# A change to a kernel

A Trainium2 kernel in raw Bass. Each change is traced through the code before it is run; then its result is given, and at the end why.

## The inputs

From the reference program:

~~~python
D_MODEL = 1024
BATCH = 1
SEQ = 512
DEPTH = 1
D_MIX = D_MODEL
DA_HEADS = 4
DA_HEAD_DIM = 64
DA_VAL_DIM = 2 * DA_HEAD_DIM
DA_QK = DA_HEADS * 2 * DA_HEAD_DIM
DA_WIDTH = DA_HEADS * DA_VAL_DIM
ML_HEADS = 4
ML_HEAD_DIM = (D_MIX - DA_WIDTH) // ML_HEADS
ML_WIDTH = ML_HEADS * ML_HEAD_DIM
ML_CONV = 4
ML_CHUNK = 64
IN_SPLITS = (DA_QK, DA_QK, DA_WIDTH, ML_WIDTH, ML_WIDTH, ML_WIDTH, ML_WIDTH, ML_HEADS, ML_HEADS)
N_IN = sum(IN_SPLITS)
MEM_LEN = 256
X_HEADS = 4
X_HEAD_DIM = D_MODEL // X_HEADS
N_GROUPS = 4
EXPERTS_PER_GROUP = 8
N_EXPERTS = N_GROUPS * EXPERTS_PER_GROUP
TOP_K = 2
D_EXPERT = 512
MOE_BLOCK = 128
Q_BLOCK = 128
ROPE_THETA = 10000.0
EPS = 1e-6
DEPTH_2 = 2
D_CONV = 512
CONV_WIDTH = 31
N_HEADS = 8
D_HEAD_OUT = 64
D_ATTN = N_HEADS * D_HEAD_OUT
D_MIX_2 = D_CONV + D_ATTN
Q_LORA = 256
KV_LORA = 128
N_IDX_HEADS = 8
D_IDX = 64
TOPK_MAX = 256
N_BUCKETS = 32
MAX_DISTANCE = 128
D_IN_PROJ = sum(SPLIT_SIZES)
_drawn_inputs = setup_inputs
def setup_inputs(seed=0):
    out = dict(first_inputs(seed))
    for name, value in second_inputs(seed + 1).items():
        if name != "x":
            out[name + "_2"] = value
    return out
def setup_inputs(seed=0):
    import zlib
    import numpy as np
    out = dict(_drawn_inputs(seed))
    spreads = {}
    factors = {'ml_conv_b': 3.072,
     'ml_norm_g': 3.132,
     'norm_x_g': 4.985,
     'norm_mem_g': 5.74,
     'b_router_group': 11.576,
     'b_router_expert': 5.286,
     'conv_b_2': 3.305,
     'conv_ln_b_2': 4.816,
     'q_norm_g_2': 3.356}
    for name, (base, spread) in spreads.items():
        noise = np.random.default_rng([zlib.crc32(name.encode()), seed]).standard_normal(out[name].shape)
        drawn = base * np.exp(spread * noise) if base else spread * noise
        out[name] = jnp.asarray(drawn.astype(out[name].dtype))
    for name, factor in factors.items():
        out[name] = (out[name] * factor).astype(out[name].dtype)
    return out
~~~

## The kernel

This version passes the check below. Parts that the changes do not touch are left out, as marked.

~~~python
import math
from contextlib import ExitStack
import numpy as np
import concourse.bass as bass
from concourse import mybir
F32 = mybir.dt.float32
U32 = mybir.dt.uint32
ALU = mybir.AluOpType
ACT = mybir.ActivationFunctionType
AX = mybir.AxisListType
T = 512
D = 1024
EPS = 1e-6
BIG = -1.0e30
TAKEN = -3.0e38
SLOTS = 5
NE = 32
CAP = 512
BLK = 64
NX = 15
NFREE = 53000
def layout(fields):
    at, n = {}, 0
    for name, w in fields:
        at[name] = (n, w)
# ... lines 26 to 45 left out
        self.at = {}
        self.plan = None
    def step(self, *name):
        self.value += self.by
        if name:
            assert name not in self.at, name
            self.at[name] = self.value
        return self.sem, self.by
    def done(self, *name):
        return self.sem, (1 if self.plan is None else self.plan[name])
    def last(self):
        return self.sem, self.value
    def again(self):
        self.plan, self.at, self.value = self.at, {}, 0
# ... lines 60 to 63 left out
    def wait_ge(self, sem, value):
        if self.seen.get(sem.name, 0) < value:
            self.seen[sem.name] = value
            self.e.wait_ge(sem, value)
class Dry:
    def same(self, *a, **k):
        return self
    wait_ge = then_inc = dma_start = indirect_dma_start = matmul = transpose = activation = copy = same
    tensor_copy = tensor_tensor = tensor_scalar = scalar_tensor_tensor = tensor_reduce = same
    tensor_tensor_scan = tensor_tensor_reduce = reciprocal = memset = max = max_index = match_replace = same
class Banks:
# ... lines 75 to 77 left out
    def again(self):
        self.full = [None] * 8
        self.of = {}
        self.turn = {}
    def take(self, pe, count, *name, among=range(8)):
        turn = self.turn.get(among, 0)
# ... lines 84 to 94 stand in the diff
    def __init__(self, views, counts):
        self.views = views
        self.counts = counts
# ... lines 98 to 105 left out
    def hold(self, eng, name, count, end):
# ... lines 107 to 110 left out
        self.ends[s] = [(count, end)]
        self.slot[name] = s
        return s
    def load(self, sp, name, src, shape, count, end):
        s = self.hold(sp, name, count, end)
        sp.e.dma_start(self.views[s](*shape), src).then_inc(*self.counts[s].step(*name))
    def at(self, name, *shape):
        return self.views[self.slot[name]](*shape)
# ... lines 119 to 126 left out
def product(pe, o, pairs, first=True, last=True):
    for j, (l, r) in enumerate(pairs):
        i = pe.e.matmul(o, l, r, start=first and j == 0, stop=last and j == len(pairs) - 1)
    return i
def build(nc, a, out):
    with ExitStack() as ctx:
# ... lines 133 to 135 left out
        def view(at, *shape):
            n = 1
            for s in shape:
                n *= s
            assert at + n <= NFREE, (at, shape)
            v = arena[:, at:at + n]
            if len(shape) == 2:
                v = v.rearrange("p (a b) -> p a b", a=shape[0])
            elif len(shape) == 3:
                v = v.rearrange("p (a b c) -> p a b c", a=shape[0], b=shape[1])
            return v
        counts = []
        def count(name, by=1):
# ... lines 149 to 151 left out
        k.view = view
        k.h3_d = nc.dram_tensor("h3_rows", [T, D], F32).ap()
        k.y_d = nc.dram_tensor("y_rows", [2 * T, D], F32).ap()
        k.tab_d = nc.dram_tensor("slot_rows", [(NE + 1) * CAP, 1], U32).ap()
# ... lines 156 to 159 left out
        k.bg_in, k.gain_in, k.gfin_in, k.wr_in = (count(n, 16) for n in ("bg_in", "gain_in", "gfin_in", "wr_in"))
# ... lines 161 to 164 left out
        k.y_in = [count(f"y_in{t}", 16) for t in range(4)]
        k.o_out = count("o_out", 16)
        k.over = {n: ctx.enter_context(nc.semaphore("over_" + n))
                  for n in ("idx", "gather", "w1", "w3", "w2", "pe", "act", "dve", "y")}
        k.banks = Banks([ctx.enter_context(nc.psum_tensor(f"bank{i}", [128, 512], F32))[:, :] for i in range(8)])
# ... lines 170 to 173 left out
        def C(name, lo=0, hi=None):
            at, w = C_AT[name]
            return cst[:, at + lo:at + (w if hi is None else hi)]
        def P(name, lo=0, hi=None):
            at, w = P_AT[name]
            return prm[:, at + lo:at + (w if hi is None else hi)]
        k.C, k.P = C, P
        k.ident = C("ident")
        k.GG = [view(c_at + C_AT["cos"][0] + l * 1024, 1024) for l in range(2)]
        x_at = p_at + P_N
        k.X = view(x_at, 4, 1024)
# ... lines 185 to 188 left out
        base = ht_at + 4136
        slots = [i * 4096 for i in range(SLOTS)] + [base + 5876, base + 9972, ht_at, base + 14068]
# ... lines 191 to 193 left out
        def small(n):
            at = used[0]
            used[0] += n
            return view(at, n)
# ... lines 198 to 217 left out
def memory(k, view, small, base, ht_at):
# ... lines 219 to 270 left out
    at = [base]
# ... lines 272 to 276 left out
    k.W12 = next_(2, 4)
    k.IDX = next_(32).bitcast(U32)
    k.IDY = next_(32).bitcast(U32)
    k.XE = next_(16).bitcast(U32)
    k.XR = next_(16).bitcast(U32)
    k.XT_ = next_(1).bitcast(U32)
    k.IXR = next_(2).bitcast(U32)
    k.IXF = next_(2)
    k.IXY = next_(2).bitcast(U32)
    moe_at = at[0]
    k.xg = [next_(1024) for j in range(2)]
    k.xt = [next_(8, BLK) for j in range(2)]
    k.hs = [next_(512) for j in range(2)]
    k.ht = [next_(4, BLK) for j in range(2)]
    k.yb = [next_(512) for j in range(2)]
    assert at[0] <= base + 5876
    k.OHS = view(base + 2304, 8, 128)
    at[0] = base + 17140
# ... lines 295 to 297 left out
    at[0] = base + 18164
# ... lines 299 to 307 left out
    k.DSTU, k.SIDU = next_(8).bitcast(U32), next_(8).bitcast(U32)
    k.CN, k.NB, k.NT, k.CU = next_(32), next_(32), next_(32), next_(32)
    k.xe, k.xb = next_(16), next_(16)
# ... lines 311 to 327 stand in the diff
    k.jk = view(q, 1024)
    k.KV = view(q + 1024, 512)
    k.KVT = view(q + 1536, 4, 128)
# ... lines 331 to 340 left out
    k.tmp.append(view(q + 8888, 512))
# ... lines 342 to 344 left out
    k.ps = [small(8) for t in range(4)]
    k.n_ss = [small(1) for t in range(4)]
    k.c_ss = [small(2) for t in range(4)]
    k.var = small(4)
def live(tick, n, pace, depth):
    for s in range(min(n - 1, tick // pace), -1, -1):
        if tick - pace * s <= depth:
            yield s, tick - pace * s
# ... lines 353 to 356 left out
def sp_ada(k, sp, l, part, n):
    lo = part * 1024 + n * 512
# ... lines 359 to 363 left out
def sp_first(k, sp):
    P, R = k.pe, k.ring
    for t in range(4):
        sp.e.dma_start(k.X[:, t, :], k.a["x"][t * 128:(t + 1) * 128, :]).then_inc(*k.x_in[t].step("x"))
    w_in = rows(k.a["w_in"], 8, 3592)
    for g, (lo, hi) in enumerate(W_IN):
# ... lines 370 to 387 left out
    first = R.slot[("w_xo", 0)]
# ... lines 389 to 420 left out
def pe_features(k, pe, tag, xn, nt, among=range(8)):
# ... lines 422 to 440 left out
def pe_by_feature(k, pe, name, count, w, f, src, among=range(8)):
# ... lines 442 to 447 left out
    P, A, V, B, R = k.pe, k.act, k.dve, k.banks, k.ring
# ... lines 449 to 481 left out
    P, A, V, B = k.pe, k.act, k.dve, k.banks
# ... lines 483 to 485 left out
    for tick in range(2 * 15 + 7):
        for s, phase in live(tick, 16, 2, 6):
# ... lines 488 to 506 left out
def pe_mlstm(k, pe):
    P, A, V, B = k.pe, k.act, k.dve, k.banks
# ... lines 509 to 516 left out
    for tick in range(2 * 3 + 3):
        for h, phase in live(tick, 4, 2, 2):
# ... lines 519 to 521 left out
            elif phase == 2:
                for s in range(4):
                    lo = s * 128
# ... lines 525 to 535 left out
    P, A, V, B, R = k.pe, k.act, k.dve, k.banks, k.ring
# ... lines 537 to 564 left out
    P, A, V, B, R = k.pe, k.act, k.dve, k.banks, k.ring
# ... lines 566 to 576 left out
    for tick in range(7 + 6):
        for s, phase in live(tick, 8, 1, 5):
# ... lines 579 to 631 left out
    earlier = (k.C("ones"), k.ASP[:, 2 * u:2 * u + 2, :].rearrange("p t e -> p (t e)"))
# ... lines 633 to 643 left out
    P, A, V, B = k.pe, k.act, k.dve, k.banks
# ... lines 645 to 666 left out
    xg = k.xg[e % 2][0:BLK, :].rearrange("p (q k) -> p k q", k=8)
# ... lines 668 to 672 left out
    P, V, B, R = k.pe, k.dve, k.banks, k.ring
    j = e % 2
    w1, w3 = R.at(("w1", e), 8, 512), R.at(("w3", e), 8, 512)
# ... lines 676 to 685 left out
    hs = k.hs[e % 2][0:BLK, :].rearrange("p (q k) -> p k q", k=4)
# ... lines 687 to 691 left out
    P, A, V, B, R = k.pe, k.act, k.dve, k.banks, k.ring
    w2 = R.at(("w2", e), 4, 1024)
# ... lines 694 to 727 left out
def act_features(k, act, tag, nt, dst, scale, bias=None):
# ... lines 729 to 737 left out
    P, A, V, B = k.pe, k.act, k.dve, k.banks
# ... lines 739 to 761 left out
    act.e.activation(g0, g0, ACT.Exp, scale=-1.0).then_inc(*A.step())
# ... lines 763 to 765 left out
    act.e.activation(g3, g3, ACT.Exp, scale=-1.0).then_inc(*A.step("g3"))
def act_diff_attention(k, act):
    P, A, V, B = k.pe, k.act, k.dve, k.banks
    for tick in range(2 * 15 + 5):
        for s, phase in live(tick, 16, 2, 4):
# ... lines 771 to 785 left out
    P, A, V, B = k.pe, k.act, k.dve, k.banks
    act.wait_ge(*V.done("gs"))
    for tick in range(2 * 3 + 2):
        for h, phase in live(tick, 4, 2, 1):
# ... lines 790 to 804 left out
    P, A, B = k.pe, k.act, k.banks
# ... lines 806 to 823 left out
    P, A, V, B = k.pe, k.act, k.dve, k.banks
# ... lines 825 to 832 left out
    for tick in range(7 + 6):
        for s, phase in live(tick, 8, 1, 5):
# ... lines 835 to 863 left out
    P, A, V, B = k.pe, k.act, k.dve, k.banks
# ... lines 865 to 877 left out
    P, A, V, a = k.pe, k.act, k.dve, k.a
# ... lines 879 to 911 left out
def dve_features(k, dve, tag, nt, dst, scale, bias=None):
# ... lines 913 to 925 left out
    dve.e.tensor_scalar(ss, ss, 1.0 / n, EPS, ALU.mult, ALU.add).then_inc(*k.dve.step("ms", tag, t))
# ... lines 927 to 935 left out
    V = k.dve
# ... lines 937 to 945 left out
        dve.e.tensor_tensor(dst, dst, k.P(f"gpre{l}"), ALU.mult).then_inc(*V.step("scale", l))
# ... lines 947 to 954 left out
    P, A, V, B, C = k.pe, k.act, k.dve, k.banks, k.C
# ... lines 956 to 1022 left out
    P, A, V, B, C = k.pe, k.act, k.dve, k.banks, k.C
    for tick in range(2 * 15 + 7):
        for s, phase in live(tick, 16, 2, 6):
# ... lines 1026 to 1055 left out
    P, A, V, B, C = k.pe, k.act, k.dve, k.banks, k.C
    dve_copy(k, dve, k.GS, B.at("gs")[:, 0:32], "gs")
    em = k.GS[:, 16:32].rearrange("p (t h) -> p t h", t=4)
    for tick in range(2 * 3 + 3):
        for h, phase in live(tick, 4, 2, 2):
# ... lines 1061 to 1089 left out
    P, A, V, G, B = k.pe, k.act, k.dve, k.pool, k.banks
# ... lines 1091 to 1094 left out
        dve.e.tensor_scalar(k.M[:, t, :], k.M[:, t, :], k.m_ss[:, t:t + 1], None, ALU.mult).then_inc(*V.step("xn", "mem", t))
    dve_features(k, dve, "mem", 2, k.memT, k.P("gmem"))
def dve_mixer_norm(k, dve):
    P, A, V, G = k.pe, k.act, k.dve, k.pool
# ... lines 1099 to 1108 left out
    dve.e.tensor_scalar(k.s4, k.s4, 1.0 / 128, EPS, ALU.mult, ALU.add).then_inc(*V.step("ms", "da"))
# ... lines 1110 to 1121 left out
    dve.e.tensor_scalar(k.s5, k.s5, 1.0 / 128, EPS, ALU.mult, ALU.add).then_inc(*V.step("ms", "ml"))
# ... lines 1123 to 1149 left out
    dve.e.tensor_scalar(k.XNx[:, t, :], k.X[:, t, :], k.xx_ss[:, t:t + 1], None, ALU.mult).then_inc(*k.dve.step("xn", "x", t))
# ... lines 1151 to 1159 left out
    V = k.dve
# ... lines 1161 to 1166 left out
    P, A, V, B = k.pe, k.act, k.dve, k.banks
# ... lines 1168 to 1174 left out
    for tick in range(7 + 6):
        for s, phase in live(tick, 8, 1, 5):
# ... lines 1177 to 1197 left out
def dve_router_pick(k, dve, u, between=None):
    V, C = k.dve, k.C
# ... lines 1200 to 1243 left out
def dve_router_place(k, dve, u):
    V, C = k.dve, k.C
# ... lines 1246 to 1255 left out
def dve_router(k, dve):
    P, A, V, B, C = k.pe, k.act, k.dve, k.banks, k.C
# ... lines 1258 to 1279 left out
def dve_router_weights(k, dve, part):
    P, A, V, B, C = k.pe, k.act, k.dve, k.banks, k.C
# ... lines 1282 to 1301 left out
def dve_router_extra(k, dve, part):
    V, C = k.dve, k.C
# ... lines 1304 to 1332 left out
def dve_expert_rows(k, dve, e):
    P, V, B = k.pe, k.dve, k.banks
    dve.wait_ge(*P.done("xT", e))
    if e >= 2:
        dve.wait_ge(*P.done("up", e - 2))
    dve.e.tensor_copy(k.xt[e % 2], B.at("xT", e).rearrange("p (k s) -> p k s", k=8)).then_inc(*V.step("xT", e))
def dve_expert_up(k, dve, e):
    hs = k.hs[e % 2][0:BLK, :]
    dve.wait_ge(*k.act.done("up", e))
    dve.e.tensor_tensor(hs, hs, k.banks.at("up", e)[64:128, :], ALU.mult).then_inc(*k.dve.step("up", e))
def dve_expert_gated(k, dve, e):
    P, V, B = k.pe, k.dve, k.banks
# ... lines 1345 to 1347 left out
    dve.e.tensor_copy(k.ht[e % 2], B.at("gT", e)[:, 0:4 * BLK].rearrange("p (k s) -> p k s", k=4)).then_inc(*V.step("gT", e))
def dve_first(k, dve):
    P, A, V, G = k.pe, k.act, k.dve, k.pool
    for t in range(4):
        dve_mean_square(k, dve, k.x_ss[:, t:t + 1], D, "mix", t)
        dve.wait_ge(*G.done("root", "mix", t))
        dve.e.tensor_scalar(k.XN0[:, t, :], k.X[:, t, :], k.x_ss[:, t:t + 1], None, ALU.mult).then_inc(*V.step("xn", "mix", t))
# ... lines 1355 to 1364 left out
    for e in range(NE + 1):
        if e + 1 < NE:
# ... lines 1367 to 1369 left out
        if e < 3:
            dve_router_weights(k, dve, e)
        elif e < 8:
# ... lines 1373 to 1378 stand in the diff
def pool_gate_rows(k, pool, l, n):
    for what, dst, name in (("bias", k.BG, "b_gate"), ("post", k.BP, "g_post")):
        pool.e.dma_start(dst, k.a[f"{name}{l}"][:, n * 512:(n + 1) * 512].broadcast_to([128, 512])).then_inc(
            *k.bg_in.step(what, l, n))
def pool_gather(k, pool, e):
# ... lines 1384 to 1386 left out
    pool.e.indirect_dma_start(
        out=k.xg[j][0:BLK, :], out_offset=None, in_=k.h3_d,
        in_offset=bass.IndirectOffsetOnAxis(ap=k.IDX[0:BLK, e:e + 1], axis=0), bounds_check=T - 1,
        oob_is_err=False).then_inc(*k.xg_in[j].step(e))
def pool_scatter(k, pool, e):
    pool.wait_ge(*k.act.done("dn", e))
    pool.e.indirect_dma_start(
        out=k.y_d.rearrange("r (n c) -> (r n) c", n=2),
        out_offset=bass.IndirectOffsetOnAxis(ap=k.IDY[:, e:e + 1], axis=0), in_=k.yb[e % 2], in_offset=None,
        bounds_check=4 * T - 1, oob_is_err=False).then_inc(*k.y_out[e % 2].step(e))
def pool_table(k, pool, q):
    pool.wait_ge(*k.tab.done("clear"))
    pool.wait_ge(*k.dve.done("dst"))
    pool.e.indirect_dma_start(
        out=k.tab_d, out_offset=bass.IndirectOffsetOnAxis(ap=k.DSTU[:, q:q + 1], axis=0),
        in_=k.SIDU[:, q:q + 1], in_offset=None).then_inc(*k.scat.step(q))
def pool_first(k, pool):
    P, A, V = k.pe, k.act, k.dve
# ... lines 1405 to 1421 left out
    for j in range(2):
        pool.e.memset(k.xg[j], 0.0).then_inc(*k.pool.step("xg", j))
    pool.wait_ge(*V.done("idx"))
    pool.wait_ge(*k.pool.done("xg", 1))
# ... lines 1426 to 1429 left out
    for e in range(NE + 1):
        if e + 2 < NE:
# ... lines 1432 to 1436 left out
def overflow(k, sp, pe, act, dve, pool):
    P, A, V, B, C, o = k.pe, k.act, k.dve, k.banks, k.C, k.over
    w1r = k.a["w1"].rearrange("e (p k) n -> e p k n", k=8)
    w3r = k.a["w3"].rearrange("e (p k) n -> e p k n", k=8)
    w2r = k.a["w2"].rearrange("e (p k) n -> e p k n", k=4)
    tabr = k.tab_d.rearrange("(u s) o -> u s o", s=BLK)
    y_h = k.y_d.rearrange("r (n c) -> (r n) c", n=2)
    xg, xt, hs, ht, yb = k.xg[0][0:BLK, :], k.xt[0], k.hs[0][0:BLK, :], k.ht[0], k.yb[0]
    w1, w3, w2 = k.ring.views[SLOTS](8, 512), k.ring.views[SLOTS + 1](8, 512), k.ring.views[SLOTS + 2](4, 1024)
    bx, bu, bh, bd = k.banks.views[0:4]
    sp.wait_ge(*P.done("dn", NE - 1))
    sp.wait_ge(*k.scat.done(7))
    pe.wait_ge(*A.done("dn", NE - 1))
    act.wait_ge(*k.y_out[0].done(NE - 2))
    pool.wait_ge(*P.done("xT", NE - 1))
# ... lines 1452 to 1532 stand in the diff
        if l:
            sp_glu(k, sp, l)
# ... lines 1535 to 1546 left out
    sp.e.dma_start(k.out.rearrange("(t p) d -> p t d", p=128), k.X).then_inc(*k.o_out.step("out"))
# ... lines 1548 to 1554 left out
LN_AT = {"mu": 12, "sub": 13, "var": 17, "rstd": 20, "scale": 21}
# ... lines 1556 to 1559 left out
def pe_first_glu(k, pe, l, last):
    for name, count in (("u", k.dve), ("g", k.act)):
        w = k.ring.at((name, l), 8, 512)
        b = k.banks.at(name, l, 0) if last else k.banks.take(pe, count, name, l, 0, among=(6,) if name == "u" else (7,))
# ... lines 1564 to 1567 left out
        cols = slice(384, 512) if last else slice(0, 384)
        i = product(pe, b[:, cols], [(w[:, c, 0:128], k.HT[:, c, cols]) for c in range(8)])
        if last:
# ... lines 1571 to 1577 stand in the diff
        for f in range(4):
            i = pe.e.transpose(b[:, f * 128:(f + 1) * 128], xn[:, 4 * j + f, :], k.ident)
        i.then_inc(*k.pe.step("hT", l, t, j))
# ... lines 1581 to 1594 left out
def pe_out_part(k, pe, l, t, n, half, among):
    B, R = k.banks, k.ring
    b = B.take(pe, k.act, "o2", l, t, n, among=among) if half else B.at("o2", l, t, n)
    w = R.at((f"w2_out{l}", half), 4, 1024)
    pe.wait_ge(*R.landed((f"w2_out{l}", half)))
    i = product(pe, b, [(k.YT2[:, 4 * half + c, t * 128:(t + 1) * 128], w[:, c, n * 512:(n + 1) * 512]) for c in range(4)],
                bool(half), not half)
    i.then_inc(*(k.pe.step("o2 attention", l, t, n) if half else k.pe.step("o2", l, t, n)))
def pe_attend(k, pe, l):
    P, A, V, B, R = k.pe, k.act, k.dve, k.banks, k.ring
    w_uv = R.at(("w_uv", l), 8, 64)
    for tick in range(TICKS):
        for s, phase in live(tick, len(ATTEND), 2, 8):
# ... lines 1608 to 1610 left out
            half = h0 // 4
# ... lines 1612 to 1642 left out
        if tick in GC_AT:
# ... lines 1644 to 1665 left out
        if tick in (32, 36):
            pe.wait_ge(*V.done("uv", l, 0, 1))
            pe_out_part(k, pe, l, 0, (tick - 32) // 4, 1, (6, 7))
def pe_layer(k, pe, l):
    P, A, V, B, R = k.pe, k.act, k.dve, k.banks, k.ring
# ... lines 1671 to 1724 left out
    pe.wait_ge(*V.done("pw", l, 3))
    for t in range(4):
        for n in range(2):
# ... lines 1728 to 1733 stand in the diff
    for g in range(4):
        b = k.banks.take(pe, k.act, "fl", g)
# ... lines 1736 to 1741 stand in the diff
    scale, shift, b = k.MOD[:, 2 * l + 1, :], k.MOD[:, 2 * l, :], k.banks.at("hT", l, t, 0)
    act.wait_ge(*k.pe.done("hT", l, t, 0))
    for f in range(4):
        i = act.e.activation(k.HT[:, f, t * 128:(t + 1) * 128], b[:, f * 128:(f + 1) * 128], ACT.Identity,
                             scale=scale[:, f:f + 1], bias=shift[:, f:f + 1])
    i.then_inc(*k.act.step("hT", l, t, 0))
def act_c(k, act, l, t):
    A, b = k.act, k.banks.at("c", l, t)
# ... lines 1750 to 1752 left out
    act.e.activation(k.csq[:, 0:256], b[:, 0:256], ACT.Square, scale=1.0 / 16, accum_out=k.c_ss[t][:, 0:1])
    act.e.activation(k.csq[:, 256:384], b[:, 256:384], ACT.Square, scale=128 ** -0.5,
                     accum_out=k.c_ss[t][:, 1:2]).then_inc(*A.step("csq", l, t))
# ... lines 1756 to 1770 left out
def act_attend(k, act, l):
    P, A, V, B = k.pe, k.act, k.dve, k.banks
    for tick in range(TICKS):
        for s, phase in live(tick, len(ATTEND), 2, 6):
            t, h0, g = ATTEND[s]
            nk = (t + 1) * 128
            ds, E, half = k.DS[:, s % 8, :], k.tmp[s % 4], h0 // 4
            if phase == 1:
                act.wait_ge(*V.done("as", l, s))
                for j in range(g):
                    e = E[:, j * nk:(j + 1) * nk]
                    i = act.e.activation(e, e, ACT.Exp, scale=-1.0 if g == 1 else 1.0, bias=ds[:, j:j + 1],
                                         accum_out=ds[:, 4 + j:5 + j])
# ... lines 1784 to 1814 left out
def act_layer(k, act, l):
    P, A, V, B = k.pe, k.act, k.dve, k.banks
# ... lines 1817 to 1834 left out
    for i in range(62):
# ... lines 1836 to 1838 left out
        if i in GATE_AFTER:
            f = GATE_AFTER[i]
            act.wait_ge(*P.done("ga2", l, f))
            act.e.activation(k.GA[:, f, :], B.at("ga2", l, f), ACT.Silu).then_inc(*A.step("ga2", l, f))
        if i in QUERY_AFTER:
            h = QUERY_AFTER[i]
            act.wait_ge(*P.done("qq", l, h))
            act.e.activation(k.QQ[l][:, h, :], B.at("qq", l, h), ACT.Copy, scale=128 ** -0.5).then_inc(*A.step("qq", l, h))
# ... lines 1847 to 1851 left out
    for f in range(4):
        act.e.activation(k.GC[:, f, :], k.GC[:, f, :], ACT.Silu).then_inc(*A.step("gcs", l, f))
    for t in range(4):
# ... lines 1855 to 1862 left out
        act.e.activation(k.jk, yv, ACT.Square, accum_out=k.ps[t][:, 4 * l:4 * l + 1]).then_inc(*A.step("sq", "post", l, t))
        if l == 0:
# ... lines 1865 to 1867 left out
            if t:
                act.wait_ge(*A.done("sq", "pre", t - 1))
            act.e.activation(k.junk2, k.X[:, t, :], ACT.Square, accum_out=k.n_ss[t]).then_inc(*A.step("sq", "pre", t))
def act_second(k, act):
    P, A, V = k.pe, k.act, k.dve
    for g in range(4):
        act.wait_ge(*P.done("fl", g))
        for q in range(2):
            h = 2 * g + q
# ... lines 1877 to 1890 stand in the diff
    scale, shift, b = k.MOD[:, 2 * l + 1, :], k.MOD[:, 2 * l, :], k.banks.at("hT", l, t, 1)
    dve.wait_ge(*k.pe.done("hT", l, t, 1))
    for f in range(4):
        i = dve.e.tensor_scalar(k.HT[:, 4 + f, t * 128:(t + 1) * 128], b[:, f * 128:(f + 1) * 128],
                                scale[:, 4 + f:5 + f], shift[:, 4 + f:5 + f], ALU.mult, ALU.add)
    i.then_inc(*k.dve.step("hT", l, t, 1))
def dve_c_raw(k, dve, l, t):
    ss, b = k.c_ss[t], k.banks.at("c", l, t)
    dve.wait_ge(*k.act.done("csq", l, t))
    dve.e.tensor_scalar(ss, ss, 1.0, EPS, ALU.mult, ALU.add).then_inc(*k.dve.step("ms", "c", l, t))
# ... lines 1901 to 1903 left out
def dve_c(k, dve, l, t):
    ss, b = k.c_ss[t], k.banks.at("c", l, t)
    dve.wait_ge(*k.pool.done("root", "c", l, t))
    dve.e.tensor_scalar(k.KVT[:, t, :], b[:, 256:384], ss[:, 1:2], None, ALU.mult)
    dve.e.tensor_scalar(k.CQT[:, t, :], b[:, 0:256], ss[:, 0:1], None, ALU.mult).then_inc(*k.dve.step("c", l, t))
# ... lines 1909 to 1911 left out
def dve_taps(k, dve, l, first, end):
    V = k.dve
# ... lines 1914 to 1923 left out
    V = k.dve
    nk = (t + 1) * 128
    S = k.MADD[:, t, 0:nk]
# ... lines 1927 to 1931 left out
            dve.e.tensor_scalar(S, r, w, None, ALU.mult).then_inc(*V.step("is", l, n))
        else:
            dve.wait_ge(*V.done("is", l, n - 1))
            dve.e.scalar_tensor_tensor(out=S, in0=r, scalar=w, in1=S, op0=ALU.mult, op1=ALU.add).then_inc(*V.step("is", l, n))
def dve_best_keys(k, dve, l, t, rounds=range(16)):
    V, nk = k.dve, (t + 1) * 128
    S, m8 = k.MADD[:, t, 0:nk], k.M8[:, t - 1, :]
# ... lines 1939 to 1949 left out
def dve_attend(k, dve, l, tap):
    P, A, V, B = k.pe, k.act, k.dve, k.banks
    for tick in range(TICKS):
        for s, phase in live(tick, len(ATTEND), 2, 8):
# ... lines 1954 to 1956 left out
            ds, E, half = k.DS[:, s % 8, :], k.tmp[s % 4], h0 // 4
# ... lines 1958 to 1963 left out
            elif phase == 1:
# ... lines 1965 to 1968 left out
                if g == 1:
                    dve.wait_ge(*V.done("top", l, t))
                    dve.e.tensor_tensor_reduce(E[:, 0:nk], B.at("as", l, s)[:, 0:nk], k.MADD[:, t, 0:nk], -1.0, 3.0e38,
                                               ALU.add, ALU.min, ds[:, 0:1]).then_inc(*V.step("as", l, s))
                else:
# ... lines 1974 to 1976 left out
                    dve.e.tensor_reduce(ds[:, 0:g], e3, AX.X, ALU.max, negate=True).then_inc(*V.step("as", l, s))
            elif phase == 2:
                dve.wait_ge(*A.done("ae", l, s))
                dve.e.reciprocal(ds[:, 8:8 + g], ds[:, 4:4 + g]).then_inc(*V.step("ar", l, s))
# ... lines 1981 to 1987 left out
            elif phase == 8 and (h0 + g) % 4 == 0:
                ga = k.GA[:, 2 * half:2 * half + 2, t * 128:(t + 1) * 128]
                dve.wait_ge(*P.done("uv", l, t, half))
                dve.e.tensor_tensor(ga, ga, B.at("uv", l, t, half)[:, 0:256].rearrange("p (c q) -> p c q", c=2),
                                    ALU.mult).then_inc(*V.step("uv", l, t, half))
# ... lines 1993 to 2000 left out
        if tick == LN_AT["var"]:
            dve.wait_ge(*P.done("var", l))
            dve.e.tensor_scalar(k.var, B.at("var", l)[:, 0:4], 1.0, EPS, ALU.mult, ALU.add).then_inc(*V.step("var", l))
        if tick == LN_AT["scale"]:
# ... lines 2005 to 2009 left out
def dve_layer(k, dve, l):
    P, A, V, G, B = k.pe, k.act, k.dve, k.pool, k.banks
    if l == 0:
        dve_ht(k, dve, l, 0)
# ... lines 2014 to 2019 stand in the diff
    dve_c(k, dve, l, 0)
    for t in (1, 2, 3):
# ... lines 2022 to 2032 left out
    dve.e.tensor_copy(k.MADD[:, 0, 0:128], k.C("causal")).then_inc(*V.step("madd", l))
# ... lines 2034 to 2051 left out
    for t in range(4):
        ss, yv, x = k.ps[t][:, 4 * l:4 * l + 1], k.YV[t % 2], k.X[:, t, :]
        dve.wait_ge(*A.done("sq", "post", l, t))
        dve.e.tensor_scalar(ss, ss, 1.0 / D, EPS, ALU.mult, ALU.add).then_inc(*V.step("ms", "post", l, t))
        dve.wait_ge(*G.done("root", "post", l, t))
        dve.e.scalar_tensor_tensor(out=yv, in0=yv, scalar=ss, in1=k.GG[l], op0=ALU.mult, op1=ALU.mult).then_inc(*V.step())
        dve.wait_ge(*V.last())
        dve.e.tensor_tensor(x, x, yv, ALU.add).then_inc(*V.step("x2", l, t))
# ... lines 2060 to 2099 stand in the diff
        for f in (2, 3):
            for j in range(1, 31):
                yc, n = k.YC[:, f, :], 30 * (f - 2) + j - 1
# ... lines 2103 to 2106 left out
        pool.e.tensor_tensor(k.var, k.var, k.C("half").broadcast_to([128, 4]), ALU.pow).then_inc(
            *k.pool.step("root", "var", l))
        for t in range(4):
            pool_root(k, pool, k.ps[t][:, 4 * l:4 * l + 1], "post", l, t)
            if l == 0:
                pool_root(k, pool, k.n_ss[t], "pre", t)
# ... lines 2113 to 2121 left out
        at, w = C_AT[name]
# ... lines 2123 to 2160 left out
def arrange(inputs):
# ... lines 2162 to 2164 left out
        at, w = P_AT[name]
# ... lines 2166 to 2200 left out
    out = {
        "x": i["x"][0], "mem": i["mem"][0], "consts": constants(), "params": prm,
        "gffn": i["norm_ffn_g"], "gfinal": i["norm_final_g"].reshape(1, 1024),
        "w_router": np.concatenate([i["w_router_group"][0], np.zeros((1024, 4), np.float32), i["w_router_expert"][0]],
                                   axis=1),
# ... lines 2206 to 2221 left out
~~~

## The check

Each version is built for the chip and then run in the instruction-level simulator with its race detector on. The run must end, and the outputs must be finite and agree with the reference within bounds. A version can fail by a data race, a semaphore race, a deadlock, NaN or inf, wrong values, a read of memory that it has not written, or a refusal by the build. The simulator fills memory that was never written with NaN and refuses most reads of bytes that still belong to an earlier tile.

## Change 1, to the kernel above

~~~diff
--- before.py
+++ after.py
@@ -84,11 +84,13 @@
         self.turn[among] = turn + 1
         i = among[turn % len(among)]
         if self.full[i] is not None:
-            c, n = self.full[i]
-            pe.wait_ge(*c.done(*n))
-        self.full[i] = (count, name)
+            for c, n in self.full[i]:
+                pe.wait_ge(*c.done(*n))
+        self.full[i] = [(count, name)]
         self.of[name] = i
         return self.views[i]
+    def read_too(self, count, *name):
+        self.full[self.of[name]].append((count, name))
     def at(self, *name):
         return self.views[self.of[name]]
 class Ring:
@@ -311,17 +313,21 @@
     k.IDA = next_(32)
     k.XC = next_(NX, 32)
     assert at[0] <= base + 19700
-    k.Y01 = [view(moe_at + j * 4096, 4, 1024) for j in range(2)]
-    k.junky = view(moe_at + 8192, 1024)
+    both = view(base + 256, 3, 4096)
+    k.Y01 = [view(base + 256 + j * 8192, 4, 1024) for j in range(2)]
+    k.y_to = [both[:, 0:3:2, t * 1024:(t + 1) * 1024] for t in range(4)]
+    k.XG = k.Y01[1]
+    k.junky = view(base + 12544, 1024)
     k.gfin = view(base + 14068, 1024)
-    k.y_ss = view(moe_at + 10240, 2, 4)
+    k.DG = view(base + 15092, 4, 128)
+    k.s1, k.s2 = small(8), small(4)
     k.TB = view(base + 17712, 8, 256)
     k.nrel = small(8)
     k.YT2 = view(base, 8, 512)
     k.GC = view(base, 4, 512)
     k.GA = view(base + 2048, 4, 512)
     k.YC = view(base + 4096, 4, 512)
-    k.XN2 = view(base + 4096, 4, 1024)
+    k.XN2 = [view(base + 4352, 4, 1024), view(base + 4096, 4, 1024)]
     k.PADC = view(base + 6144, 4, 542)
     q = base + 6144 + 2168
     k.CQ = view(q, 2, 512)
@@ -1373,6 +1379,11 @@
             dve_router_extra(k, dve, e - 3)
         if e < NE:
             dve_expert_up(k, dve, e)
+    dve.wait_ge(*P.done("up", NE - 2))
+    for q in range(4):
+        t, j = 2 * (q // 2) + 1, q % 2
+        i = dve.e.tensor_scalar(k.DG[:, q, :], k.ident, k.W12[:, j, t:t + 1], None, ALU.mult)
+    i.then_inc(*V.step("dg"))
 def pool_root(k, pool, ss, *name):
     pool.wait_ge(*k.dve.done("ms", *name))
     pool.e.tensor_tensor(ss, ss, k.C("half").broadcast_to([128, ss.shape[1]]), ALU.pow).then_inc(*k.pool.step("root", *name))
@@ -1452,81 +1463,83 @@
     for eng in (sp, pe, act, dve, pool):
         eng.wait_ge(*V.done("extra"))
     _, (total,) = k.nc.values_load_multi_w_load_instructions(k.XT_[0:1, 0:1], min_val=0, max_val=NX)
-    for x in range(NX):
-        with k.nc.If(total > x):
-            ev = sp.e.value_load(k.XE[0:1, x:x + 1], min_val=0, max_val=NE - 1)
-            rv = sp.e.value_load(k.XR[0:1, x:x + 1], min_val=0, max_val=NE * CAP // BLK)
-            slots = tabr[bass.ds(rv, 1), :, :].rearrange("u s o -> (u s) o")
-            for h in range(2):
-                sp.e.dma_start(k.IXR[64 * h:64 * h + 64, 0:1], slots).then_inc(o["idx"], 16)
-            for w, wr, name in ((w1, w1r, "w1"), (w3, w3r, "w3"), (w2, w2r, "w2")):
-                sp.e.dma_start(w, wr[bass.ds(ev, 1)].rearrange("e p k n -> (e p) k n")).then_inc(o[name], 16)
-            sp.e.wait_ge(o["y"], 16 * x + 16)
-            dve.e.wait_ge(o["idx"], 32 * x + 32)
-            dve.e.tensor_copy(k.IXF[:, 0:1], k.IXR[:, 0:1]).then_inc(o["dve"], 1)
-            dve.e.wait_ge(o["dve"], 7 * x + 1)
-            dve.e.tensor_scalar(k.IXF[:, 1:2], k.IXF[:, 0:1], float(T), -float(T), ALU.is_ge, ALU.mult).then_inc(o["dve"], 1)
-            dve.e.wait_ge(o["dve"], 7 * x + 2)
-            dve.e.tensor_tensor(k.IXR[:, 1:2], k.IXF[:, 0:1], k.IXF[:, 1:2], ALU.add)
-            dve.e.tensor_scalar(k.IXF[:, 0:1], k.IXF[:, 0:1], 2.0, C("high"), ALU.mult, ALU.add).then_inc(o["dve"], 1)
-            dve.e.wait_ge(o["dve"], 7 * x + 3)
-            dve.e.tensor_copy(k.IXY[:, 0:1], k.IXF[:, 0:1]).then_inc(o["dve"], 1)
-            pool.e.wait_ge(o["dve"], 7 * x + 4)
-            pool.e.indirect_dma_start(
-                out=xg, out_offset=None, in_=k.h3_d,
-                in_offset=bass.IndirectOffsetOnAxis(ap=k.IXR[0:BLK, 1:2], axis=0), bounds_check=T - 1,
-                oob_is_err=False).then_inc(o["gather"], 16)
-            pe.e.wait_ge(o["gather"], 16 * x + 16)
-            if x:
-                pe.e.wait_ge(o["act"], 2 * x)
-            for c in range(8):
-                i = pe.e.transpose(bx[:, c * BLK:(c + 1) * BLK], xg.rearrange("p (q k) -> p k q", k=8)[:, c, :],
-                                   k.ident[0:BLK, 0:BLK])
-            i.then_inc(o["pe"], 1)
-            dve.e.wait_ge(o["pe"], 4 * x + 1)
-            dve.e.tensor_copy(xt, bx.rearrange("p (k s) -> p k s", k=8)).then_inc(o["dve"], 1)
-            pe.e.wait_ge(o["w1"], 16 * x + 16)
-            pe.e.wait_ge(o["w3"], 16 * x + 16)
-            pe.e.wait_ge(o["dve"], 7 * x + 5)
-            for c in range(8):
-                product(pe, bu[0:BLK, :], [(xt[:, c, :], w1[:, c, :])], c == 0, c == 7)
-                i = product(pe, bu[64:128, :], [(xt[:, c, :], w3[:, c, :])], c == 0, c == 7)
-            i.then_inc(o["pe"], 1)
-            act.e.wait_ge(o["pe"], 4 * x + 2)
-            act.e.activation(hs, bu[0:BLK, :], ACT.Silu).then_inc(o["act"], 1)
-            dve.e.wait_ge(o["act"], 2 * x + 1)
-            dve.e.tensor_tensor(hs, hs, bu[64:128, :], ALU.mult).then_inc(o["dve"], 1)
-            pe.e.wait_ge(o["dve"], 7 * x + 6)
-            for c in range(4):
-                i = pe.e.transpose(bh[:, c * BLK:(c + 1) * BLK], hs.rearrange("p (q k) -> p k q", k=4)[:, c, :],
-                                   k.ident[0:BLK, 0:BLK])
-            i.then_inc(o["pe"], 1)
-            dve.e.wait_ge(o["pe"], 4 * x + 3)
-            dve.e.tensor_copy(ht, bh[:, 0:4 * BLK].rearrange("p (k s) -> p k s", k=4)).then_inc(o["dve"], 1)
-            pe.e.wait_ge(o["w2"], 16 * x + 16)
-            pe.e.wait_ge(o["dve"], 7 * x + 7)
-            for c in range(4):
-                for n in range(2):
-                    i = product(pe, bd[64 * n:64 * n + 64, :], [(ht[:, c, :], w2[:, c, n * 512:(n + 1) * 512])], c == 0, c == 3)
-            i.then_inc(o["pe"], 1)
-            act.e.wait_ge(o["pe"], 4 * x + 4)
-            act.e.copy(yb, bd).then_inc(o["act"], 1)
-            pe.e.wait_ge(o["act"], 2 * x + 2)
-            pool.e.wait_ge(o["act"], 2 * x + 2)
-            pool.e.indirect_dma_start(
-                out=y_h, out_offset=bass.IndirectOffsetOnAxis(ap=k.IXY[:, 0:1], axis=0), in_=yb, in_offset=None,
-                bounds_check=4 * T - 1, oob_is_err=False).then_inc(o["y"], 16)
-        with k.nc.Else():
-            pass
+    with k.nc.If(total > 0):
+        for x in range(NX):
+            with k.nc.If(total > x):
+                ev = sp.e.value_load(k.XE[0:1, x:x + 1], min_val=0, max_val=NE - 1)
+                rv = sp.e.value_load(k.XR[0:1, x:x + 1], min_val=0, max_val=NE * CAP // BLK)
+                slots = tabr[bass.ds(rv, 1), :, :].rearrange("u s o -> (u s) o")
+                for h in range(2):
+                    sp.e.dma_start(k.IXR[64 * h:64 * h + 64, 0:1], slots).then_inc(o["idx"], 16)
+                for w, wr, name in ((w1, w1r, "w1"), (w3, w3r, "w3"), (w2, w2r, "w2")):
+                    sp.e.dma_start(w, wr[bass.ds(ev, 1)].rearrange("e p k n -> (e p) k n")).then_inc(o[name], 16)
+                sp.e.wait_ge(o["y"], 16 * x + 16)
+                dve.e.wait_ge(o["idx"], 32 * x + 32)
+                dve.e.tensor_copy(k.IXF[:, 0:1], k.IXR[:, 0:1]).then_inc(o["dve"], 1)
+                dve.e.wait_ge(o["dve"], 7 * x + 1)
+                dve.e.tensor_scalar(k.IXF[:, 1:2], k.IXF[:, 0:1], float(T), -float(T), ALU.is_ge, ALU.mult).then_inc(o["dve"], 1)
+                dve.e.wait_ge(o["dve"], 7 * x + 2)
+                dve.e.tensor_tensor(k.IXR[:, 1:2], k.IXF[:, 0:1], k.IXF[:, 1:2], ALU.add)
+                dve.e.tensor_scalar(k.IXF[:, 0:1], k.IXF[:, 0:1], 2.0, C("high"), ALU.mult, ALU.add).then_inc(o["dve"], 1)
+                dve.e.wait_ge(o["dve"], 7 * x + 3)
+                dve.e.tensor_copy(k.IXY[:, 0:1], k.IXF[:, 0:1]).then_inc(o["dve"], 1)
+                pool.e.wait_ge(o["dve"], 7 * x + 4)
+                pool.e.indirect_dma_start(
+                    out=xg, out_offset=None, in_=k.h3_d,
+                    in_offset=bass.IndirectOffsetOnAxis(ap=k.IXR[0:BLK, 1:2], axis=0), bounds_check=T - 1,
+                    oob_is_err=False).then_inc(o["gather"], 16)
+                pe.e.wait_ge(o["gather"], 16 * x + 16)
+                if x:
+                    pe.e.wait_ge(o["act"], 2 * x)
+                for c in range(8):
+                    i = pe.e.transpose(bx[:, c * BLK:(c + 1) * BLK], xg.rearrange("p (q k) -> p k q", k=8)[:, c, :],
+                                       k.ident[0:BLK, 0:BLK])
+                i.then_inc(o["pe"], 1)
+                dve.e.wait_ge(o["pe"], 4 * x + 1)
+                dve.e.tensor_copy(xt, bx.rearrange("p (k s) -> p k s", k=8)).then_inc(o["dve"], 1)
+                pe.e.wait_ge(o["w1"], 16 * x + 16)
+                pe.e.wait_ge(o["w3"], 16 * x + 16)
+                pe.e.wait_ge(o["dve"], 7 * x + 5)
+                for c in range(8):
+                    product(pe, bu[0:BLK, :], [(xt[:, c, :], w1[:, c, :])], c == 0, c == 7)
+                    i = product(pe, bu[64:128, :], [(xt[:, c, :], w3[:, c, :])], c == 0, c == 7)
+                i.then_inc(o["pe"], 1)
+                act.e.wait_ge(o["pe"], 4 * x + 2)
+                act.e.activation(hs, bu[0:BLK, :], ACT.Silu).then_inc(o["act"], 1)
+                dve.e.wait_ge(o["act"], 2 * x + 1)
+                dve.e.tensor_tensor(hs, hs, bu[64:128, :], ALU.mult).then_inc(o["dve"], 1)
+                pe.e.wait_ge(o["dve"], 7 * x + 6)
+                for c in range(4):
+                    i = pe.e.transpose(bh[:, c * BLK:(c + 1) * BLK], hs.rearrange("p (q k) -> p k q", k=4)[:, c, :],
+                                       k.ident[0:BLK, 0:BLK])
+                i.then_inc(o["pe"], 1)
+                dve.e.wait_ge(o["pe"], 4 * x + 3)
+                dve.e.tensor_copy(ht, bh[:, 0:4 * BLK].rearrange("p (k s) -> p k s", k=4)).then_inc(o["dve"], 1)
+                pe.e.wait_ge(o["w2"], 16 * x + 16)
+                pe.e.wait_ge(o["dve"], 7 * x + 7)
+                for c in range(4):
+                    for n in range(2):
+                        i = product(pe, bd[64 * n:64 * n + 64, :], [(ht[:, c, :], w2[:, c, n * 512:(n + 1) * 512])], c == 0, c == 3)
+                i.then_inc(o["pe"], 1)
+                act.e.wait_ge(o["pe"], 4 * x + 4)
+                act.e.copy(yb, bd).then_inc(o["act"], 1)
+                pe.e.wait_ge(o["act"], 2 * x + 2)
+                pool.e.wait_ge(o["act"], 2 * x + 2)
+                pool.e.indirect_dma_start(
+                    out=y_h, out_offset=bass.IndirectOffsetOnAxis(ap=k.IXY[:, 0:1], axis=0), in_=yb, in_offset=None,
+                    bounds_check=4 * T - 1, oob_is_err=False).then_inc(o["y"], 16)
+            with k.nc.Else():
+                pass
+    with k.nc.Else():
+        pass
 def sp_second(k, sp):
     P, A, V, R = k.pe, k.act, k.dve, k.ring
     sp.wait_ge(*A.done("dn", NE - 1))
     for j in range(2):
         sp.wait_ge(*k.y_out[j].done(NE - 2 + j))
+    y = k.y_d.rearrange("(j t p) c -> t p j c", j=2, t=4)
     for t in range(4):
-        for j in range(2):
-            lo = j * T + t * 128
-            sp.e.dma_start(k.Y01[j][:, t, :], k.y_d[lo:lo + 128, :]).then_inc(*k.y_in[t].step(j))
+        sp.e.dma_start(k.y_to[t], y[t]).then_inc(*k.y_in[t].step("y"))
     for l in range(2):
         def half_out(j, end):
             R.load(sp, (f"w2_out{l}", j), chunks(k.a[f"w2_out{l}"][j * 512:(j + 1) * 512, :], 4), (4, 1024), P, end)
@@ -1571,7 +1584,7 @@
             i.then_inc(*k.pe.step(name, l, 0))
 def pe_ht(k, pe, l, t):
     B, among = k.banks, HT_BANKS[t]
-    xn = k.XN2[:, t, :].rearrange("p (q k) -> p k q", k=8)
+    xn = k.XN2[l][:, t, :].rearrange("p (q k) -> p k q", k=8)
     pe.wait_ge(*k.dve.done("xn", l, t))
     for j in range(2):
         b = B.take(pe, k.dve if j else k.act, "hT", l, t, j, among=among)
@@ -1728,6 +1741,16 @@
             pe_out_part(k, pe, l, t, n, 0, None)
         if l == 0 and t > 1:
             pe_ht(k, pe, 1, t - 2)
+def pe_row_sum(k, pe, t):
+    bs = [k.banks.take(pe, k.dve, "ys", t, n) for n in range(2)]
+    for n in range(2):
+        k.banks.read_too(k.act, "ys", t, n)
+        product(pe, bs[n], [(k.ident, k.X[:, t, n * 512:(n + 1) * 512])], True, False)
+    pe.wait_ge(*k.dve.done("dg"))
+    pe.wait_ge(*k.y_in[t].done("y"))
+    for n in range(2):
+        product(pe, bs[n], [(k.DG[:, 2 * (t // 2) + j, :], k.Y01[j][:, t, n * 512:(n + 1) * 512]) for j in range(2)],
+                False, True).then_inc(*k.pe.step("ys", t, n))
 def pe_second(k, pe):
     fh = k.ring.at(("fh",), 8, 256)
     pe.wait_ge(*k.ring.landed(("fh",)))
@@ -1736,6 +1759,8 @@
         for q in range(2):
             i = product(pe, b[:, q * 256:(q + 1) * 256], [(k.C("flip"), fh[:, 2 * g + q, :])])
         i.then_inc(*k.pe.step("fl", g))
+    for t in (1, 3):
+        pe_row_sum(k, pe, t)
     for l in range(2):
         pe_layer(k, pe, l)
 def act_ht(k, act, l, t):
@@ -1877,14 +1902,25 @@
             i = act.e.activation(k.TB[:, h, :], k.banks.at("fl", g)[:, q * 256:(q + 1) * 256], ACT.Identity, scale=1.0,
                                  bias=k.nrel[:, h:h + 1])
         i.then_inc(*A.step("fl", g))
-    for tick in range(3 + 3):
-        for t, phase in live(tick, 4, 1, 2):
-            if phase != 1:
-                n = phase // 2
-                act.wait_ge(*V.done("first", t, n))
-                act.wait_ge(*A.last())
-                act.e.activation(k.junky, k.X[:, t, :], ACT.Square,
-                                 accum_out=k.y_ss[:, n, t:t + 1]).then_inc(*A.step("sq", "first", n, t))
+    for tick in range(3 + 2):
+        for t, phase in live(tick, 4, 1, 1):
+            s1, s2 = k.s1[:, 2 * t:2 * t + 2], k.s2[:, t:t + 1]
+            act.wait_ge(*A.last())
+            if phase == 1:
+                act.wait_ge(*V.done(*(("ys", t, 1) if t % 2 else ("xg", t))))
+                act.e.activation(k.junky, k.XG[:, t, :], ACT.Square, scale=1.0 / 32, accum_out=s2).then_inc(*A.step("sq", "xg", t))
+            elif t % 2 == 0:
+                act.wait_ge(*V.done("first", t))
+                act.e.activation(k.junky, k.X[:, t, :], ACT.Square, scale=1.0 / 32,
+                                 accum_out=s1[:, 0:1]).then_inc(*A.step("sq", "first", t))
+            else:
+                for n in range(2):
+                    act.wait_ge(*P.done("ys", t, n))
+                    act.e.activation(k.junky[:, n * 512:(n + 1) * 512], k.banks.at("ys", t, n), ACT.Square, scale=1.0 / 32,
+                                     accum_out=s1[:, n:n + 1]).then_inc(*A.step("ys", t, n))
+    for t in range(4):
+        act.wait_ge(*k.pool.done("root", "first", 0, t))
+        act.e.activation(k.X[:, t, :], k.XG[:, t, :], ACT.Copy, scale=k.s1[:, 2 * t:2 * t + 1]).then_inc(*A.step("x1", t))
     for l in range(2):
         act_layer(k, act, l)
 def dve_ht(k, dve, l, t):
@@ -2014,6 +2050,8 @@
         dve_ht(k, dve, l, 1)
         dve_ht(k, dve, l, 2)
     dve_ht(k, dve, l, 3)
+    if l == 0:
+        dve.wait_ge(*A.done("x1", 3))
     dve.e.memset(k.PADC[:, :, 0:30], 0.0).then_inc(*V.step())
     dve_c_raw(k, dve, l, 0)
     dve_glu(k, dve, l, 0)
@@ -2060,40 +2098,54 @@
         if l == 0:
             dve_mean_square(k, dve, k.n_ss[t], D, "pre", t)
             dve.wait_ge(*G.done("root", "pre", t))
-            dve.e.tensor_scalar(k.XN2[:, t, :], x, k.n_ss[t], None, ALU.mult).then_inc(*V.step("xn", 1, t))
+            dve.e.tensor_scalar(k.XN2[1][:, t, :], x, k.n_ss[t], None, ALU.mult).then_inc(*V.step("xn", 1, t))
             for u in ((), (0,), (1, 2), ())[t]:
                 dve_ht(k, dve, 1, u)
 def dve_second(k, dve):
     P, A, V, G = k.pe, k.act, k.dve, k.pool
-    for tick in range(3 + 5):
-        for t, phase in live(tick, 4, 1, 4):
-            x = k.X[:, t, :]
-            if phase == 0:
+    for tick in range(3 + 4):
+        for t, phase in live(tick, 4, 1, 3):
+            x, s1, s2 = k.X[:, t, :], k.s1[:, 2 * t:2 * t + 2], k.s2[:, t:t + 1]
+            r1 = s1[:, 0:1]
+            if phase == 0 and t % 2 == 0:
+                dve.wait_ge(*k.y_in[t].done("y"))
                 for j in range(2):
-                    dve.wait_ge(*k.y_in[t].done(1))
                     dve.wait_ge(*V.last())
                     dve.e.scalar_tensor_tensor(out=x, in0=k.Y01[j][:, t, :], scalar=k.W12[:, j, t:t + 1], in1=x,
-                                               op0=ALU.mult, op1=ALU.add).then_inc(*(V.step("first", t, 0) if j else V.step()))
-            elif phase in (1, 3):
-                n = phase // 2
-                ss = k.y_ss[:, n, t:t + 1]
-                dve.wait_ge(*A.done("sq", "first", n, t))
-                dve.e.tensor_scalar(ss, ss, 1.0 / D, EPS, ALU.mult, ALU.add).then_inc(*V.step("ms", "first", n, t))
+                                               op0=ALU.mult, op1=ALU.add).then_inc(*(V.step("first", t) if j else V.step()))
+            elif phase == 1:
+                dve.wait_ge(*k.gfin_in.done("final"))
+                if t % 2 == 0:
+                    dve.wait_ge(*V.done("first", t))
+                    dve.e.tensor_tensor(k.XG[:, t, :], x, k.gfin, ALU.mult).then_inc(*V.step("xg", t))
+                    dve.wait_ge(*A.done("sq", "first", t))
+                    dve.e.tensor_scalar(r1, r1, EPS, None, ALU.add).then_inc(*V.step("ms", "first", 0, t))
+                else:
+                    for n in range(2):
+                        half = slice(n * 512, (n + 1) * 512)
+                        dve.wait_ge(*P.done("ys", t, n))
+                        dve.e.tensor_tensor(k.XG[:, t, half], k.banks.at("ys", t, n), k.gfin[:, half],
+                                            ALU.mult).then_inc(*V.step("ys", t, n))
+                    dve.wait_ge(*A.done("ys", t, 1))
+                    dve.e.tensor_scalar(r1, r1, s1[:, 1:2], EPS, ALU.add, ALU.add).then_inc(*V.step("ms", "first", 0, t))
             elif phase == 2:
                 dve.wait_ge(*G.done("root", "first", 0, t))
-                dve.wait_ge(*k.gfin_in.done("final"))
-                dve.e.scalar_tensor_tensor(out=x, in0=x, scalar=k.y_ss[:, 0, t:t + 1], in1=k.gfin, op0=ALU.mult,
-                                           op1=ALU.mult).then_inc(*V.step("first", t, 1))
-            else:
+                dve.wait_ge(*A.done("sq", "xg", t))
+                dve.e.tensor_scalar(s2, s2, r1, r1, ALU.mult, ALU.mult).then_inc(*V.step())
+                dve.wait_ge(*V.last())
+                dve.e.tensor_scalar(s2, s2, EPS, None, ALU.add).then_inc(*V.step("ms", "first", 1, t))
+            elif phase == 3:
                 dve.wait_ge(*G.done("root", "first", 1, t))
-                dve.e.tensor_scalar(k.XN2[:, t, :], x, k.y_ss[:, 1, t:t + 1], None, ALU.mult).then_inc(*V.step("xn", 0, t))
+                dve.e.tensor_scalar(k.XN2[0][:, t, :], k.XG[:, t, :], r1, s2, ALU.mult, ALU.mult).then_inc(*V.step("xn", 0, t))
     for l in range(2):
         dve_layer(k, dve, l)
 def pool_second(k, pool):
-    for tick in range(3 + 4):
-        for t, phase in live(tick, 4, 1, 3):
-            if phase in (1, 3):
-                pool_root(k, pool, k.y_ss[:, phase // 2, t:t + 1], "first", phase // 2, t)
+    for tick in range(3 + 3):
+        for t, phase in live(tick, 4, 1, 2):
+            if phase == 1:
+                pool_root(k, pool, k.s1[:, 2 * t:2 * t + 1], "first", 0, t)
+            elif phase == 2:
+                pool_root(k, pool, k.s2[:, t:t + 1], "first", 1, t)
     for l in range(2):
         for t in range(4):
             pool_root(k, pool, k.c_ss[t], "c", l, t)
~~~

### Trace

1. The hunks, in order.
- `Banks`: `full[i]` becomes a list, and `read_too` adds a second reader.
- Layout: `Y01`, `y_to`, `XG`, `junky`, `DG`, `s1`, `s2` and a two-entry `XN2`.
- `dve_first`: writes `DG`, step "dg".
- `overflow`: an outer `If(total > 0)`.
- `sp_second`: one DMA per t, step "y".
- `pe_ht`: reads `XN2[l]`.
- `pe_row_sum` for t = 1, 3: two banks each.
- `act_second`: new squares and the "x1" copies.
- `dve_layer`: a wait on "x1", 3.
- `dve_second` and `pool_second`: new phases; `XN2[1]` is used for layer 1.

2. Banks. `take` now loops over the list and replaces it with `[(count, name)]`. "ys" gets `(dve, ys)` from `take` and `(act, ys)` from `read_too`. DVE steps `("ys", t, n)` and ACT steps `("ys", t, n)`, so both names resolve. Four "fl" takes followed by four "ys" takes use eight distinct banks of the default turn. The later `HT_BANKS` takes look up `full` by bank, so they wait for both readers.

3. Layout, as offsets from `base`.
- `Y01[0]` is 256..4352, `XN2[0]` 4352..8448, `Y01[1]` = `XG` 8448..12544, `junky` 12544..13568, `gfin` 14068..15092, `DG` 15092..15604.
- Is `W12` overwritten? The expert buffers sum to 2048+1024+1024+512+1024 = 5632, and `assert at[0] <= base + 5876` puts `moe_at` at or below 244. `W12` lies below that, so it is safe from a start at 256.
- `both[:, 0:3:2, ...]` picks rows 0 and 2, at 256 and 8448: exactly the two `Y01` views.

4. The y load. `"(j t p) c -> t p j c"` gives row j*512+t*128+p, which is the old `lo`. Source and destination are both [128, 2, 1024]. One increment of 16 replaces two, and every reader asks for "y". Before it, SP waits for `A.done("dn", NE - 1)` and both `y_out`; each taken overflow pass made SP wait on `o["y"]`. Old `xg`, `yb` and the weights in slots 5 and 6 are therefore consumed before the bytes are replaced.

5. `DG` lies in ring slot 8 (14068..18164). Is a weight still read there? DVE waits for `P.done("up", NE - 2)`, which frees w1 and w3 of expert 30. Which weight holds slot 8 last is decided in left-out lines. Overflow uses slots 5 to 7 only. `W12` comes from passes e < 3, and the wait on "up" 30 lies far behind it through PE. PE reads `DG` after `dve.done("dg")`.

6. Outer `If`. The body is indented unchanged, and its semaphore values still count from x = 0. Each inner `If` has its `Else`, and the outer `Else` follows the outer block directly. With total 0 nothing is incremented and nothing in it is awaited later.

7. PE row sums, t = 1. Identity times X starts the group with `first=True, last=False`; two DG products continue with `first=False, last=True`. The two open groups are in different banks, so the zero-region rule of the Trainium skill's PSUM page does not interfere. `DG[2*(t//2)+j]` uses indices 0, 1 for t = 1 and 2, 3 for t = 3, matching q in `dve_first`. The sum is X + W12·Y as before.

8. Overwriting `Y01[1]` with `XG`. For even t, DVE waits for `V.done("first", t)` after its own reads. For odd t, half n is written after `P.done("ys", t, n)`, and the products of that step read only half n. The overlap is ordered.

9. Two readers of one bank. ACT squares "ys" after `P.done("ys", t, n)`; DVE multiplies the same bank after the same wait. Nothing orders these reads against each other. The Trainium skill's PSUM page says two engines reading the same bank and quadrant at once collide on hardware. Does this count as a race here? Both are reads, so no data hazard follows from memory contents. Whether the race detector reports a read pair is not shown; this remains a risk. For t = 1 ACT reads in tick 1, while DVE first does t = 0 phase 1 and the t = 2 additions, so overlap is possible but not forced.

10. Deadlock across ticks.
- ACT tick 0 waits for first(0). Tick 1 waits for PE ys(1), then xg(0).
- DVE tick 1 writes xg(0), then waits for sq(0) from ACT tick 0.
- DVE tick 2 adds t = 2, then for t = 1 waits for ACT ys(1,1) of tick 1; for t = 0 it waits for Pool's root and ACT's sq xg(0), also tick 1.
- Pool tick 2 follows that order, t = 1 phase 1 then t = 0 phase 2.
- The last: t = 3 has ACT phases in ticks 3 and 4, DVE phases 1 to 3 in ticks 4 to 6, Pool in ticks 4 and 5. The ranges 5, 7 and 6 reach them. PE needs only "dg", y_in and bank readers. No cycle.

11. Values. Scale 1/32 squared gives the mean over 1024. For odd t, `r1 + s1[:, 1:2] + EPS` joins both halves. After the root, s2 = mean((x·g)²)·r1² + EPS, which is the mean square of the normalised row. `XN2[0]` = XG·r1·s2 and X = XG·r1 agree with the old two-stage result. `s1` and `s2` are written by ACT before DVE reads them, through "sq" and "ys". All small operands are F32, and each DVE instruction has at most one PSUM input.

12. X and `XG` afterwards. ACT overwrites X[t] after `root first 0 t`, which follows the DVE "ms", the PE "ys" and the squares that read X. DVE's second norm reads `XG`, not X. ACT's copies read `XG`, and DVE's later buffer `KVT` at 9848 overlaps `XG`; `dve.wait_ge(*A.done("x1", 3))` after `dve_ht` 3 closes that. It also orders the later "x2" read of X. ACT's own scratch in the `q` area follows its copies; its order against DVE's xn(3) rests on left-out lines of `act_layer`.

13. `XN2[1]` keeps 4096..8192 and is written and read as layer 1 in both places. `ACT.Copy` with a [128,1] scale is legal as an operand form, since the activation-table page lets scale be a per-partition pointer. The added `small` columns number 12, and the total cannot be formed.

14. Forecast. No certain fault was found. The riskiest access is the joint read of the "ys" banks by ACT and DVE: its reuse is closed by `read_too`, its overlap is only read against read. The reuse of `Y01[1]` as `XG` is closed by `P.done("ys", t, n)` and `V.done("first", t)`. Passing is likelier than not, with a bank conflict as the main alternative.

Verdict before the run: it passes the check (chance of passing: 66 in 100).

### Result

The version failed with a data race.

~~~text
PsumBankConflict: PSUM bank conflict (core 0): DVE READ(bank6) and the earlier Activation READ(bank6) both use PSUM bank 6, partitions 0-31, and nothing orders them: the earlier instruction is Activation instruction #279 and engine DVE is only synchronized with Activation instructions through #278.
Prior Instruction I-8471 : ACT Activation wait:S[pe]>=376 out=[dt.float32@arena_set+45191:[[53000, 128], [1, 512]], dt.float32@arena_set+52893:[[53000, 128], [1, 1]]] in=[dt.float32@bank6_set:[[512, 128], [1, 512]], 0, 0.03125, 0] func=ActivationFunctionType.Square  update:S[act]++1
Current Instruction I-9418 : DVE TensorTensor wait:S[pe]>=376 out=[dt.float32@arena_set+42119:[[53000, 128], [1, 512]]] in=[dt.float32@bank6_set:[[512, 128], [1, 512]], dt.float32@arena_set+46715:[[53000, 128], [1, 512]]] op=AluOpType.mult  update:S[dve]++1
~~~

## Trying a fix

Step 9 found it. The base is 46715 - 14068 = 32647, so output 45191 is `junky` and 42119 is `XG[:, 1, 0:512]`: `ys(1, 0)` in bank 6. Both readers wait only for pe 376. DVE must also await ACT's step for each half.

~~~diff
--- before.py
+++ after.py
@@ -2125,4 +2125,5 @@
                         half = slice(n * 512, (n + 1) * 512)
                         dve.wait_ge(*P.done("ys", t, n))
+                        dve.wait_ge(*A.done("ys", t, n))
                         dve.e.tensor_tensor(k.XG[:, t, half], k.banks.at("ys", t, n), k.gfin[:, half],
                                             ALU.mult).then_inc(*V.step("ys", t, n))
~~~

The new wait puts each DVE read of a "ys" bank behind ACT's square, for both halves of t = 1 and 3. ACT computes the squares in tick t, before it asks DVE for `xg` of the preceding row, so no cycle arises. No count or space changes. The main risk is hidden: `XN2[0]` now reaches 8448, past `q` at 8312, and left-out scratch writes there may race with `pe_ht`. A pass remains likelier. Chance of passing: 74 in 100.

The patched version passed the check.

The run confirms that the added wait on `A.done("ys", t, n)` closes the reported conflict and builds no deadlock; the patched version was not run on a chip. It cures the fault and gives up only the overlap of the two reads of one bank. ACT may still square half 1 while DVE multiplies half 0. "DVE must also await ACT's step" is too strict: making ACT wait for DVE's step would order the pair too.

## Why change 1 failed

The rule is in the Trainium skill's PSUM page: ScalarE and VectorE must not access one bank and quadrant together, even when both only read. Such reads were measured to raise an error and mostly return wrong data, so the fault is one a chip meets whenever the two reads overlap in time. Before the change these sums stayed in SBUF: DVE built them in `k.X` and ACT squared `k.X`, so no PSUM bank had two readers here.

The trace in hindsight. Step 9 found the place but then assumed that "Both are reads, so no data hazard follows from memory contents", and step 14 played the overlap down as "only read against read". The overlap is indeed read against read, but the conclusion that it holds no data hazard is false: the PSUM page that step 9 cites counts reads against reads as collisions that return wrong data.

"Overlap is possible but not forced" was no comfort either. The check objects that nothing orders the pair, whatever the timing.

The code showed the needed form elsewhere: `dve_c_raw` waits for `k.act.done("csq", l, t)` before `dve_c` reads the bank that ACT squared.

Step 2 correctly saw that the next `take` waits for both readers, but that protects reuse by PE and says nothing about the readers between themselves. The conflict should have ranked as certain.

To carry over. When a change gives one PSUM bank a second reader on another engine, check that, where both touch one quadrant, one read waits for the other's completion, directly or through other waits; a shared wait on the producer does not order ScalarE and VectorE reads of the same bank and quadrant.
